# A change to a kernel

A Trainium2 kernel in raw Bass. Each change is traced through the code before it is run; then its result is given, and at the end why.

## The inputs

From the reference program:

~~~python
D_MODEL = 2048
BATCH = 1
SEQ = 256
DEPTH = 1
CHUNK = 64
PLE_DIM = 256
DN_HEADS = 16
DN_HEAD_DIM = 128
DN_WIDTH = DN_HEADS * DN_HEAD_DIM
SHORT_CONV = 4
CONV_CH = D_MODEL
CONV_KERNEL = 31
N_BRANCHES = 2
EPS = 1e-6
IN_SIZES = (3 * DN_WIDTH,
            DN_WIDTH,
            DN_HEADS,
            DN_HEADS,
            2 * CONV_CH,
            CONV_CH,
            N_BRANCHES * D_MODEL)
IN_COLS = sum(IN_SIZES)
N_HEADS = 16
QK_NOPE_DIM = 128
ROPE_DIM = 64
V_HEAD_DIM = 128
Q_LORA_RANK = 512
KV_LORA_RANK = 512
MLA_WIDTH = N_HEADS * V_HEAD_DIM
CONV_WIDTH = D_MODEL
CONV_K = 3
ROPE_THETA = 10000.0
RMS_EPS = 1e-6
BLOCK_Q = 128
IN_SPLIT = [
    Q_LORA_RANK,
    KV_LORA_RANK,
    ROPE_DIM,
    MLA_WIDTH,
    CONV_WIDTH,
    CONV_WIDTH,
    CONV_WIDTH,
    CONV_WIDTH,
    D_MODEL,
    D_MODEL,
]
IN_TOTAL = sum(IN_SPLIT)
_drawn_inputs = setup_inputs
def setup_inputs(seed=0):
    out = dict(first_inputs(seed))
    for name, value in second_inputs(seed + 1).items():
        if name != "x":
            out[name + "_2"] = value
    return out
def setup_inputs(seed=0):
    import zlib
    import numpy as np
    out = dict(_drawn_inputs(seed))
    spreads = {}
    factors = {'b_gate': 8.0,
     'b_dw': 2.892,
     'ln_b': 6.536,
     'pre_norm_g_2': 2.822,
     'q_a_norm_g_2': 8.0,
     'kv_a_norm_g_2': 8.0,
     'post_norm_g_2': 5.432}
    for name, (base, spread) in spreads.items():
        noise = np.random.default_rng([zlib.crc32(name.encode()), seed]).standard_normal(out[name].shape)
        drawn = base * np.exp(spread * noise) if base else spread * noise
        out[name] = __import__('jax').numpy.asarray(drawn.astype(out[name].dtype))
    for name, factor in factors.items():
        out[name] = (out[name] * factor).astype(out[name].dtype)
    return out
~~~

## The kernel

This version passes the check below. Parts that the changes do not touch are left out, as marked.

~~~python
from contextlib import ExitStack
import concourse.bass as bass
from concourse import mybir
ALU = mybir.AluOpType
ACT = mybir.ActivationFunctionType
AX = mybir.AxisListType
F32 = mybir.dt.float32
F32R = mybir.dt.float32r
I32 = mybir.dt.int32
P = 128
TOK = 256
TT = TOK // P
D = 2048
KT = D // P
NB = 512
NJ = D // NB
CT = NB // P
# ... lines 18 to 27 left out
HEADS, DK = 16, 128
SEQ_CHUNK = 64
GH = 4
TAPS = 31
LEVELS = 5
NCH = TOK // SEQ_CHUNK
SCAN = 2 * (NCH - 1)
CHUNK_ROWS = [slice(c * SEQ_CHUNK, (c + 1) * SEQ_CHUNK) for c in range(TOK // 2 // SEQ_CHUNK)]
SHORT = 4
PLE = 256
C_QKV = 0
C_Z = 3 * D
C_BA = C_Z + D
C_GLU = C_BA + 2 * HEADS
C_ZB = C_GLU + 2 * D
C_GATE = C_ZB + D
# ... lines 44 to 53 left out
C2_CIN = C2_ZM + D
C2_BG = C2_CIN + D
C2_CG = C2_BG + D
C2_ZC = C2_CG + D
C2_GM = C2_ZC + D
C2_GC = C2_GM + D
# ... lines 60 to 65 left out
N_ROWS = R_SC + 3 * SHORT
SQ_X, SQ_LN, SQ_MIX, SQ_PLE, SQ_X2, SQ_OUT = range(1, 7)
RSTD_X, RSTD_LN, RSTD_MIX, RSTD_PLE, RSTD_X2, RSTD_QA, RSTD_KV, RSTD_OUT = range(1, 9)
OP_HT, OP_X1, OP_H2, OP_LAT = 0, NJ, 2 * NJ, 3 * NJ
OP_M, OP_ATTN, OP_Y = 0, NJ, 2 * NJ
ROWS_X = TT
ROWS_PLE = ROWS_X + TT * NJ
TANH_ZB, TANH_Z, TANH_PLE, TANH_ZC, TANH_ZM = 0, NJ, 2 * NJ, 3 * NJ, 4 * NJ
MASK_IDENT, MASK_TRI, MASK_LVL, MASK_CAUSAL = range(1, 5)
# ... lines 75 to 81 stand in the diff
SLOTS = SLOT_SC + 2
AT_ROWS2 = N_ROWS % ROW_SLOT * KT
R2_QA, R2_KV, R2_DN, N_ROWS2 = 0, 4, 8, 9
# ... lines 85 to 92 stand in the diff
        self.kn, self.hn, self.bn = len(halves), sum(n for n, _ in halves), blocks
def plan():
    full = (2, HALF)
    order = [
        ("GLU0", 1, [full] * 4, 1),
        ("BA", 1, [(1, KT * 2 * HEADS)], 0),
# ... lines 99 to 109 left out
        ("KR", 1, [(1, KT * ROPE)], 0),
# ... lines 111 to 119 left out
    for name, iters, chunks, blocks in order:
        phases[name] = Phase(k, len(halves), b, iters, chunks, blocks)
        for _ in range(iters):
# ... lines 123 to 129 left out
class Chain:
    def __init__(self, eng, sem):
        self.eng, self.sem, self.n = eng, sem, 0
    def inc(self, ins):
        ins.then_inc(self.sem, 1)
        self.n += 1
# ... lines 136 to 141 left out
    def step(self):
        self.eng.sem_inc(self.sem, 1)
# ... lines 144 to 150 left out
def build_layer(nc, t, out):
# ... lines 152 to 154 left out
    def sem(name):
        if name not in sems:
            sems[name] = ctx.enter_context(nc.semaphore(name))
        return sems[name]
# ... lines 159 to 176 left out
    with ctx:
# ... lines 178 to 185 left out
        ones_mean = sb("ones_mean", [P, P])
# ... lines 187 to 209 left out
        with ExitStack() as st:
# ... lines 211 to 236 left out
            szT = s1("szT", [P, KT, TOK])
            lnsq = s1("lnsq", [P, CT, TOK])
            lnt = s1("lnt", [P, CT, TOK])
            luh, lul = s1("luh", [P, CT, TOK], F32R), s1("lul", [P, CT, TOK], F32R)
            var = s1("var", [P, TT])
            rows = s1("rows", [P, TOK])
            rdiag = s1("rdiag", [P, TT, P])
        with ExitStack() as st:
            s1 = lambda n, shape, dt=F32: sb(n, shape, dt, st)
            praw = s1("praw", [P, TT, NB])
            cpad = s1("cpad", [P, GH, SHORT - 1 + TOK])
            cy = s1("cy", [P, GH, TOK])
# ... lines 249 to 254 left out
            wq4 = s1("wq4", [P, 3, GH, SHORT])
# ... lines 256 to 315 left out
        X = ctx.enter_context(nc.psum_tensor("aux", [P, 4, NB], F32))
# ... lines 317 to 319 left out
        def used(ph, hl, i=0):
            return HL + ph.h0 + hl + 1 + i * ph.hn
        def freed(ph, bl, i=0):
# ... lines 323 to 325 left out
        def _(sp):
# ... lines 327 to 342 left out
            def rows(src):
                return src.rearrange("r (k c) -> (r k) c", c=P)
            def place(r, n):
                slot, at = divmod(r * KT, P)
                return crow[at:at + n * KT, slot]
            for r, name in ((R_GPRE, "g_pre"), (R_LNG, "ln_g"), (R_LNB, "ln_b")):
                sp.dma_start(place(r, 1), rows(t[name])).then_inc(sem("gains_rows_landed"), 16)
            sp.dma_start(place(R_GPRE2, 1), rows(t["pre_norm_g_2"].rearrange("(a n) -> a n", a=1))).then_inc(sem("gains_rows_landed"), 16)
            sp.dma_start(place(R_CW2, TAPS2), rows(t["conv_w_2"])).then_inc(sem("gains_rows_landed"), 16)
# ... lines 352 to 355 left out
            sp.dma_start(place(R_BDW, 1), rows(t["b_dw"])).then_inc(sem("rows_landed"), 16)
# ... lines 357 to 410 left out
        def _(pool):
# ... lines 412 to 416 left out
            pool.sem_inc(sem("mask_ready"), 1)
            c.link(g.memset(neg_half[:], -0.5))
            def rsqrt(dst, src, scale, ready, value, post=None, half=None, square=None):
                pool.wait_ge(ready, value)
                n = src.shape[-1]
                c.link(g.tensor_scalar(dst, src, scale, EPS, ALU.mult, ALU.add))
                c.link(g.tensor_tensor(dst, dst, neg_half[:, 0:1].to_broadcast([P, n]), ALU.pow))
                if post is not None:
                    c.link(g.tensor_scalar(dst, dst, post, None, ALU.mult))
                if half is not None:
                    c.inc(g.tensor_scalar(half, dst, 0.5, None, ALU.mult))
                    c.link(g.tensor_tensor(square, dst, dst, ALU.mult))
                pool.sem_inc(sem("rstd_ready"), 1)
            rsqrt(stat[:, 2:4], stat[:, 0:2], 1.0 / D, sem("square_ready"), SQ_X)
# ... lines 431 to 435 left out
            for m in (same, tri_incl, strict_lo):
# ... lines 437 to 440 left out
                c.link(g.affine_select(out=v, in_=v, compare_op=ALU.is_ge, fill=0.0, base=SEQ_CHUNK - 1,
                                       pattern=[[SEQ_CHUNK, P // SEQ_CHUNK], [0, SEQ_CHUNK]], channel_multiplier=-1))
# ... lines 443 to 447 left out
            for n in range(2):
                c.link(g.memset(half_ones[n * SEQ_CHUNK:(n + 1) * SEQ_CHUNK, n, :], 1.0))
            c.link(g.memset(ones_mean[:], 1.0 / D))
            pool.sem_inc(sem("mask_ready"), 1)
# ... lines 452 to 464 left out
            for rows_ in CHUNK_ROWS:
# ... lines 466 to 470 left out
            pool.sem_inc(sem("mask_ready"), 1)
            def bias(i):
                pool.dma_start(bgt[:, 0, :], t["b_gate"][0, bass.ds(i * NB, NB)].partition_broadcast(P)).then_inc(sem("bias_landed"), 16)
                pool.dma_start(bgt[:, 1, :], t["b_gate"][0, bass.ds(i * NB + D, NB)].partition_broadcast(P)).then_inc(sem("bias_landed"), 16)
# ... lines 475 to 478 left out
                                   tile[:].rearrange("p t n -> p (t n)")).then_inc(sem("gate_out"), 16)
            bias(0)
            c.restart()
            with pool.Fori(0, PH["GLU"].iters) as i:
                gates_out(i)
# ... lines 484 to 493 stand in the diff
            def inverse_norm(i, dst, src, n, post):
                pool.wait_ge(sem("qk_square"), i * 2 + (n + 1))
                c.step()
                c.link(g.tensor_scalar(dcol[:, dst], dcol[:, src], 0.25, EPS, ALU.mult, ALU.add))
# ... lines 498 to 508 left out
            def columns_k(i, first):
                heads = bass.ds(i * GH, GH)
                inverse_norm(i, 2, 9, 1, 0.5)
                if not first:
                    pool.wait_ge(sem("scan_ready"), i * SCAN)
                    c.step()
                c.link(g.tensor_copy(degl[:], egl[:, :, :, heads]))
                pool.sem_inc(sem("cols_ready"), 1)
            def delta_norm(d):
                pool.wait_ge(sem("o_square"), d + 1)
                c.step()
                c.link(g.tensor_scalar(dcol[:, 10], dcol[:, 11], 1.0 / DK, EPS, ALU.mult, ALU.add))
                c.link(g.tensor_tensor(dcol[:, 10], dcol[:, 10], neg_half[:, 0:1].to_broadcast([P, TT, GH]), ALU.pow))
                pool.sem_inc(sem("o_rstd"), 1)
# ... lines 523 to 528 left out
            def reload(src, dst, ph, i, q):
                pool.wait_ge(w_used, used(ph, ph.hn - 7 + 2 * q, i))
                for n, r in enumerate(dst):
                    pool.dma_start(r[:, CT * q:CT * (q + 1), :].rearrange("p a b -> p (a b)"), src[n, q]).then_inc(sem(f"operand_landed{q}"), 16)
            ln_out(0)
            ln_out(1)
# ... lines 535 to 541 left out
            pool.sem_inc(sem("zeros_ready"), 1)
# ... lines 543 to 586 left out
            for j in range(NJ):
# ... lines 588 to 590 left out
                if j == 1:
                    rsqrt(stat[:, 6:8], stat[:, 4:6], 1.0 / D, sem("square_ready"), SQ_MIX)
            rsqrt(stat[:, 10:12], stat[:, 8:10], 0.25 / D, sem("square_ready"), SQ_PLE, post=0.5)
            pool.wait_ge(sem("op_ready"), OP_H2 - OP_X1 + NJ)
            pool.dma_start(tok(x2_dram), mix[:]).then_inc(sem("x2_out"), 16)
            rsqrt(stat[:, 14:16], stat[:, 12:14], 1.0 / D, sem("square_ready"), SQ_X2, half=stat[:, 40:42], square=stat[:, 42:44])
# ... lines 597 to 600 left out
            pool.sem_inc(sem("mask_ready"), 1)
            rsqrt(stat[:, 48:50], stat[:, 44:46], 1.0 / LORA, acc_free[0], freed(PH["QA"], 0))
            rsqrt(stat[:, 50:52], stat[:, 46:48], 1.0 / LORA, acc_free[1], freed(PH["KVA"], 0))
            pool.sem_inc(sem("ost_free"), 1)
            pool.sem_inc(sem("ct_free"), 1)
            c.restart()
            with pool.Fori(0, NJ) as i:
# ... lines 608 to 611 left out
                pool.sem_inc(sem("ost_free"), 1)
# ... lines 613 to 618 left out
                pool.sem_inc(sem("ct_free"), 1)
# ... lines 620 to 630 left out
            rsqrt(stat[:, 62:64], stat[:, 60:62], 1.0 / D, sem("square_ready"), SQ_OUT)
        @block.scalar
        def _(act):
            c = Chain(act, sem("act_order"))
            A = nc.scalar.activation
            def split(h, i=0, hn=0, kn=0):
# ... lines 637 to 641 left out
                nc.scalar.copy(w_hi[:, h % HL, 0:n], raw[:, k % RAW, x * HALF:x * HALF + n]).then_inc(hi_ready, 1)
            def ahead(ph, hl, i=0):
                split(ph.h0 + hl + LEAD, i, ph.hn, ph.kn)
            def sig(ins, name, value):
                ins.then_inc(sem(name), 1)
                act.wait_ge(sem(name), value)
# ... lines 648 to 650 left out
            def x_scaled(q):
                A(xt[:, 0, q * NB:(q + 1) * NB], xt[:, 0, q * NB:(q + 1) * NB], ACT.Copy, scale=stat[:, 2:3]).then_inc(sem("xn0_ready"), 1)
            def stationary_hi(dst, kt, bank, scale_col, tr_sem, tr_value, hi_sem, hi_value):
                act.wait_ge(tr_sem, tr_value)
                c.inc(A(dst[:, kt], X[:, bank, 0:TOK], ACT.Copy, scale=scale_col[0]))
                sig(A(dst[:, kt + 1], X[:, bank, TOK:2 * TOK], ACT.Copy, scale=scale_col[1]), hi_sem, hi_value)
# ... lines 657 to 668 left out
            def decays_softplus():
# ... lines 670 to 674 left out
                act.sem_inc(sem("table_ready"), 1)
            def decays_exp():
                act.wait_ge(sem("small_done"), SMALL_DECAYS)
# ... lines 678 to 680 left out
                act.sem_inc(sem("table_ready"), 1)
            def decays_kend():
                act.wait_ge(sem("prep_ready"), PREP_KEND)
                c.link(A(kend[:], kend[:], ACT.Exp))
                act.sem_inc(sem("table_ready"), 1)
            def rope_sines():
# ... lines 687 to 689 left out
                act.sem_inc(sem("table_ready"), 1)
# ... lines 691 to 763 left out
            def szT_copy(j):
                act.wait_ge(sem("zT_tr"), j + 1)
                for q in range(2):
                    sig(A(szT[:, j * CT + 2 * q:j * CT + 2 * q + 2], X[:, 2 + q].rearrange("p (a b) -> p a b", a=2), ACT.Copy, scale=0.25),
                        "szT_ready", 2 * j + q + 1)
            def z_steps(hl):
                if at_block(hl, 0) is not None:
                    z_block(at_block(hl, 0))
                if at_block(hl, 3) is not None:
                    szT_copy(at_block(hl, 3))
            for hl in range(ph.hn):
# ... lines 775 to 782 stand in the diff
                for n, (evac, _, pad, (_, conv_end), silu, back) in enumerate(OWN):
                    if hl == back + 1 and n < 2:
                        dst = (qtok, ktok)[n]
                        act.wait_ge(sem("tok_tr"), i * 3 + (n + 1))
                        if not first:
                            act.wait_ge(sem(("qT_tr", "kT_tr")[n]), i * 2)
                        c.inc(nc.scalar.copy(dst[:, 0].rearrange("p h d -> p (h d)"), X[:, 2]))
                        sig(nc.scalar.copy(dst[:, 1].rearrange("p h d -> p (h d)"), X[:, 3]), "tok_ready", i * 2 + (n + 1))
                        sig(A(cy[:].rearrange("p h n -> p (h n)"), dst[:].rearrange("p t h d -> p (t h d)"), ACT.Square),
                            "qk_sq", i * 2 + (n + 1))
                for n, (evac, _, pad, (_, conv_end), silu, back) in enumerate(OWN):
                    if hl == evac:
                        if n or not first:
                            act.wait_ge(sem("ch_tr"), i * 3 + n)
                        act.wait_ge(w_used, used(ph, 8 * n + 7, i))
                        for x in range(TT):
                            nc.scalar.copy(praw[:, x], acc[:, n % 2, x]).then_inc(acc_free[n % 2], 1)
                    if hl == pad:
                        act.wait_ge(sem("ch_tr"), i * 3 + (n + 1))
                        act.wait_ge(sem("conv4_done"), i * 3 + (n + 1))
                        b = OWN_BANKS[n]
                        c.inc(nc.scalar.copy(cpad[:, 0:2, SHORT - 1:], X[:, b].rearrange("p (a b) -> p a b", a=2)))
                        sig(nc.scalar.copy(cpad[:, 2:4, SHORT - 1:], X[:, b + 1].rearrange("p (a b) -> p a b", a=2)),
                            "cpad_ready", i * 3 + (n + 1))
                    if hl == silu:
                        act.wait_ge(sem("conv4_done"), i * 3 + (n + 2))
                        if n or not first:
# ... lines 810 to 815 stand in the diff
                for x in range(TT):
                    for h in range(GH):
                        ins = A(vb[:, x, h], X[:, 2 + x, h * DK:(h + 1) * DK], ACT.Copy, scale=dcol[:, 6, x, h:h + 1])
                        if (x, h) != (TT - 1, GH - 1):
                            c.inc(ins)
# ... lines 821 to 823 left out
            def bank_copies(dst, banks, tr, dv, name, per=2, at=0):
                for x in range(TT):
                    act.wait_ge(sem(tr), dv(per, at + x + 1))
                    sig(nc.scalar.copy(dst[:, x].rearrange("p h d -> p (h d)"), X[:, banks[x]]), name, dv(per, at + x + 1))
            def delta(hl, dv):
                if hl == 1:
                    bank_copies(kT, (0, 1), "kT_tr", dv, "kT_ready")
                if hl == 2:
                    act.wait_ge(sem("decay_done"), dv(1, 1))
                    sig(A(decT[:].rearrange("p t h i -> p (t h i)"), X[:, 0], ACT.Exp), "decT_ready", dv(1, 1))
                if hl == 4:
                    bank_copies(qT, (0, 1), "qT_tr", dv, "qT_ready")
                if hl == 5:
                    act.wait_ge(sem("tinv_tr"), dv(1, 1))
                    sig(nc.scalar.copy(tinv[:].rearrange("p t h i -> p (t h i)"), X[:, 2]), "tinv_ready", dv(1, 1))
# ... lines 839 to 841 left out
                if hl in (18, 20, 22, 24):
                    n = (hl - 18) // 2
                    x, rows = n // 2, slice(n % 2 * SEQ_CHUNK, (n % 2 + 1) * SEQ_CHUNK)
                    act.wait_ge(sem("o_done"), dv(4, n + 1))
                    sig(nc.scalar.copy(otok[rows, x].rearrange("p h d -> p (h d)"), X[rows, 1]), "o_ready", dv(4, n + 1))
                if hl == 25:
                    sig(A(osq[:].rearrange("p t h d -> p (t h d)"), otok[:].rearrange("p t h d -> p (t h d)"), ACT.Square), "o_sq", dv(2, 1))
                if hl == 27:
                    act.wait_ge(sem("o_rstd"), dv(1, 1))
                    for x in range(TT):
                        for h in range(GH):
                            ins = A(otok[:, x, h], otok[:, x, h], ACT.Copy, scale=dcol[:, 10, x, h:h + 1])
                            if (x, h) != (TT - 1, GH - 1):
                                c.inc(ins)
                    sig(ins, "o_sq", dv(2, 2))
                if hl == 30:
                    act.wait_ge(sem("oT_tr"), dv(1, 1))
                    for q in range(2):
# ... lines 860 to 872 stand in the diff
                        ins = A(lnsq[:, a], y[:, kt], ACT.Identity, scale=pc[:, kt, R_LNG:R_LNG + 1], bias=pc[:, kt, R_LNB:R_LNB + 1])
                    else:
                        ins = A(lnt[:, a], y[:, kt], ACT.Tanh, scale=lnh[:, kt, 0:1], bias=lnh[:, kt, 1:2])
                    ins.then_inc(sem("ln_value"), 1)
            def ln_square(q, tile):
                act.wait_ge(sem("ln_centered"), q + 1)
                if q >= 2:
                    act.wait_ge(sem("ln_sq_used"), q - 1)
                sig(A(tile[:].rearrange("p a b -> p (a b)"), y[:, CT * q:CT * (q + 1)].rearrange("p a b -> p (a b)"), ACT.Square), "ln_sq", q + 1)
            for hl in range(ph.hn):
                ahead(ph, hl)
# ... lines 884 to 904 stand in the diff
            c.restart()
            with act.Fori(1, NJ) as i:
                dv = lambda per, n: i * per + (n - per)
                for hl in range(ph.hn):
                    ahead(ph, hl, i)
                    delta(hl, dv)
                    own(ph, hl, i, False)
# ... lines 912 to 919 left out
            def transposed_hi(banks, dst, tr, tr_value, name, value, scale):
                act.wait_ge(sem(tr), tr_value)
                for q in range(2):
                    sig(A(dst(q), X[:, banks[q]].rearrange("p (a b) -> p a b", a=2), ACT.Copy, scale=scale), name, value - 1 + q)
# ... lines 924 to 931 left out
            def evac_square(dst, ssq, scratch, ph, bl, i, scale=lambda x: 1.0):
                s = (ph.b0 + bl) % 2
                act.wait_ge(w_used, used(ph, 8 * bl + 7, i))
                for x in range(TT):
                    c.link(A(dst(x), acc[:, s, x], ACT.Copy, scale=scale(x)))
                for x in range(TT):
                    A(scratch(x), dst(x), ACT.Square, accum_out=ssq(x)).then_inc(acc_free[s], 1)
                act.wait_ge(acc_free[s], freed(ph, bl, i))
            act.wait_ge(sem("small_done"), SMALL_P)
            sig(nc.scalar.copy(pTh[:].rearrange("p a b -> p (a b)"), X[:, 2]), "p_hi", 1)
# ... lines 942 to 953 left out
            for hl in range(ph.hn):
                ahead(ph, hl)
                if hl % 2:
                    act.wait_ge(w_used, used(ph, hl))
                    for s in range(2):
                        for x in range(TT):
                            nc.scalar.copy(e[:, x, (hl - 1 + s) * NB:(hl + s) * NB], acc[:, s, x]).then_inc(acc_free[s], 1)
            def stationary_block(dst, j, base, scale=lambda kt: 1.0):
                act.wait_ge(sem("op_tr"), base - OP_X1 + j + 1)
                bank0 = 2 * (j % 2)
                for q in range(2):
                    for a in range(2):
                        kt = CT * j + 2 * q + a
# ... lines 967 to 1021 left out
            def heads_evac(dst, bl, i, n=NB):
                act.wait_ge(w_used, used(ph, 2 * bl + 1, i))
                for x in range(TT):
                    nc.scalar.copy(dst(x), acc[:, bl % 2, x, 0:n]).then_inc(acc_free[bl % 2], 1)
# ... lines 1026 to 1029 left out
            with act.Fori(0, ph.iters) as i:
                for hl in range(ph.hn):
# ... lines 1032 to 1051 left out
                    if hl == 16:
                        act.wait_ge(w_used, used(ph, 15, i))
                        for x in range(TT):
                            A(cg[:, x], acc[:, 0, x], ACT.Copy, scale=rstd2(x)).then_inc(acc_free[0], 1)
# ... lines 1056 to 1110 left out
        def _(dve):
# ... lines 1112 to 1114 left out
            def sig(ins, name, value):
                ins.then_inc(sem(name), 1)
                dve.wait_ge(sem(name), value)
            def split(h, i=0, hn=0):
# ... lines 1119 to 1122 left out
                V.tensor_tensor(w_lo[:, h % HL, 0:n], raw[:, k % RAW, x * HALF:x * HALF + n],
                                w_hi[:, h % HL, 0:n].bitcast(F32), ALU.subtract).then_inc(lo_ready, 1)
# ... lines 1125 to 1135 left out
            def gated(dst, tanh, s, done, free):
                dve.wait_ge(w_used, done)
                for x in range(TT):
                    V.scalar_tensor_tensor(dst(x), tanh(x), 1.0, acc[:, s, x], ALU.add, ALU.mult).then_inc(acc_free[s], 1)
                dve.wait_ge(acc_free[s], free)
            dve.sem_inc(lo_ready, LO_CREDIT)
            c.inc(V.memset(upad[:, :, 0:TAPS - 1], 0.0))
            c.wait()
            dve.sem_inc(sem("conv_done"), 1)
# ... lines 1145 to 1150 left out
            sig(V.tensor_tensor(stat[:, 0:2], stat[:, 40:42], stat[:, 42:44], ALU.add), "square_ready", SQ_X)
            dve.wait_ge(sem("rows_tr"), TR_GAINS)
            c.link(V.tensor_copy(pc[:, :, R_LNG:R_LNG + N_GAINS], X[:, 3, 0:N_GAINS * KT].rearrange("p (r k) -> p k r", k=KT)))
            dve.sem_inc(sem("prep_ready"), 1)
# ... lines 1155 to 1157 left out
            def rope_angles():
# ... lines 1159 to 1169 left out
                dve.sem_inc(sem("prep_ready"), 1)
# ... lines 1171 to 1175 left out
            def columns():
# ... lines 1177 to 1183 left out
                dve.sem_inc(sem("prep_ready"), 1)
# ... lines 1185 to 1205 left out
            def decays_in():
# ... lines 1207 to 1215 left out
                dve.sem_inc(sem("prep_ready"), 1)
            def decays_log():
# ... lines 1218 to 1222 left out
                dve.sem_inc(sem("prep_ready"), 1)
            def decays_end():
# ... lines 1225 to 1229 left out
                dve.sem_inc(sem("prep_ready"), 1)
# ... lines 1231 to 1235 left out
            def gate_bias(kind, ph, bl, i, value):
                dve.wait_ge(sem("bias_landed"), 32 * value)
                dve.wait_ge(w_used, used(ph, 8 * bl + 7, i))
                for x in range(TT):
                    V.tensor_tensor((gtA, gtB)[kind][:, x], acc[:, kind, x], bgt[:, kind, :], ALU.add).then_inc(acc_free[kind], 1)
# ... lines 1241 to 1272 left out
            with dve.Fori(0, ph.iters) as i:
                steps = [(k, a, i) for k in range(1, TAPS) for a in range(CT)]
                tap.apart = CT
                for hl in range(ph.hn):
# ... lines 1277 to 1285 left out
                    conv_steps(steps, hl, 4, 31)
                c.wait()
                dve.sem_inc(sem("conv_done"), 1)
# ... lines 1289 to 1291 left out
            LAST = NJ - 1
            steps = [(k, a, LAST) for k in range(1, TAPS) for a in range(CT)]
            tap.apart = CT
            for hl in range(ph.hn):
# ... lines 1296 to 1305 left out
                conv_steps(steps, hl, 4, 44)
            gate_bias(1, ph, 1, 0, NJ)
            ph = PH["ZB"]
            def z_gate(j):
                dve.wait_ge(sem("tanh_ready"), TANH_ZB + j + 1)
                gated(lambda x: sz0[:, x], lambda x: th0[:, x], j % 2, used(PH["ZB"], 8 * j + 7), freed(PH["ZB"], j))
# ... lines 1312 to 1321 stand in the diff
                ahead(ph, hl)
                if at_block(hl, 1) is not None:
                    z_gate(at_block(hl, 1))
                conv_steps(steps, 16 + hl, 4, 44)
                if 16 + hl == 44:
                    c.wait()
# ... lines 1328 to 1346 stand in the diff
                                c.inc(V.tensor_scalar(cy[:, h], win, w, None, ALU.mult))
                            else:
                                c.inc(V.scalar_tensor_tensor(cy[:, h], win, w, cy[:, h], ALU.mult, ALU.add))
                    if hl == conv_end:
                        c.wait()
                        dve.sem_inc(sem("conv4_done"), 1)
                    if hl == silu:
                        dve.wait_ge(sem("cth_ready"), i * 3 + (n + 1))
                        sig(V.scalar_tensor_tensor(flat(cth), flat(cth), 1.0, flat(cy), ALU.add, ALU.mult), "s_ready", i * 3 + (n + 1))
                    if hl == back + 2 and n < 2:
                        dve.wait_ge(sem("qk_sq"), i * 2 + (n + 1))
                        sig(V.tensor_reduce(col(8 + n), cy[:].rearrange("p a n -> p (a n)").rearrange("p (m d) -> p m d", d=DK), AX.X, ALU.add),
                            "qk_square", i * 2 + (n + 1))
                if hl == 31:
                    dve.wait_ge(sem("cols_ready"), i + 1)
                    c.link(V.tensor_tensor(th(ktok), th(ktok), over(col(2), DK), ALU.mult))
                    c.link(V.tensor_tensor(th(kb), th(ktok), over(col(3), DK), ALU.mult))
                    dve.sem_inc(sem("kb_ready"), 1)
# ... lines 1365 to 1367 left out
            def delta(hl, dv):
                if hl == 0:
                    sig(V.tensor_tensor(th(gm), rep(tri_c[:], TC2), over(col(7), SEQ_CHUNK), ALU.mult), "gm_ready", dv(1, 1))
# ... lines 1371 to 1381 left out
                if hl == 3:
# ... lines 1383 to 1387 left out
                    sig(V.tensor_tensor(th(uinv), rep(ident_c[:], TC2), th(xs), ALU.subtract), "uinv_ready", dv(1, 1))
# ... lines 1389 to 1396 left out
                for l in range(LEVELS):
# ... lines 1398 to 1400 left out
                    if hl == 7 + 2 * l:
                        dve.wait_ge(sem("ly_done"), dv(LEVELS, l + 1))
                        if l < LEVELS - 1:
# ... lines 1404 to 1407 left out
                            ins = V.tensor_tensor(early(th(tinv)), early(th(tinv)), early(chunks(2)), ALU.subtract)
                        else:
                            for r in CHUNK_ROWS:
                                ins = V.tensor_tensor(th(uwide)[r, :, r], th(uinv)[r], chunks(0)[r], ALU.subtract)
# ... lines 1412 to 1415 left out
                for n in range(NCH):
                    x, rows = n // 2, slice(n % 2 * SEQ_CHUNK, (n % 2 + 1) * SEQ_CHUNK)
                    if hl == 17 + 2 * n and n:
                        dve.wait_ge(sem("scan_done"), dv(SCAN, 2 * n))
                        v = us[rows, x].rearrange("p h d -> p (h d)")
                        sig(V.tensor_tensor(v, v, X[rows, 0], ALU.subtract), "scan_ready", dv(SCAN, 2 * n))
                    if hl == 18 + 2 * n and n < NCH - 1:
# ... lines 1423 to 1425 left out
                        else:
                            for h in range(GH):
                                ins = V.scalar_tensor_tensor(state[:, h], state[:, h], degl[:, x, n % 2, h:h + 1],
                                                             X[:, 0, h * DK:(h + 1) * DK], ALU.mult, ALU.add)
# ... lines 1430 to 1433 left out
                if hl == 25:
                    dve.wait_ge(sem("o_sq"), dv(2, 1))
                    sig(V.tensor_reduce(col(11), th(osq), AX.X, ALU.add), "o_square", dv(1, 1))
# ... lines 1437 to 1439 left out
                if hl == 31:
                    for q in range(2):
                        dve.wait_ge(sem("oT_hi"), dv(2, q + 1))
                        sig(V.scalar_tensor_tensor(ol[:, 2 * q:2 * q + 2], X[:, q].rearrange("p (a b) -> p a b", a=2), pc2[:, R2_DN:R2_DN + 1],
                                                   oh[:, 2 * q:2 * q + 2].bitcast(F32), ALU.mult, ALU.subtract), "oT_lo", dv(2, q + 1))
            dve.wait_ge(sem("gate_out"), 32 * NJ)
            dve.wait_ge(sem("mask_ready"), MASK_LVL)
            c.link(V.memset(cpad[:, :, 0:SHORT - 1], 0.0))
            dve.sem_inc(sem("conv4_done"), 1)
# ... lines 1449 to 1462 stand in the diff
                        c.inc(V.tensor_scalar(rdiag[:, x], ident[:], var[:, x:x + 1], float(D), ALU.mult, ALU.mult))
                    c.wait()
                    dve.sem_inc(sem("rdiag_ready"), 1)
                if hl in LN_NORM:
                    ln_norm(LN_NORM.index(hl))
# ... lines 1468 to 1478 stand in the diff
                dv = lambda per, n: i * per + (n - per)
                for hl in range(ph.hn):
                    ahead(ph, hl, i)
                    delta(hl, dv)
                    own(ph, hl, i)
# ... lines 1484 to 1487 left out
            def branch_b(j):
# ... lines 1489 to 1491 left out
                dve.sem_inc(sem("gy_ready"), 1)
# ... lines 1493 to 1498 left out
            def merge(j):
# ... lines 1500 to 1502 left out
                sig(V.tensor_tensor(mtmp, mtmp, gy[:, :, j * NB:(j + 1) * NB], ALU.add), "m_ready", OP_M + j + 1)
            def merged_lo(hi, lo, j, base):
                for q in range(2):
                    dve.wait_ge(sem("m_hi"), 2 * (base + j) + q + 1)
                    kt = slice(CT * j + 2 * q, CT * j + 2 * q + 2)
                    sig(V.scalar_tensor_tensor(lo[:, kt], X[:, q].rearrange("p (a b) -> p a b", a=2), 0.5,
                                               hi[:, kt].bitcast(F32), ALU.mult, ALU.subtract), "m_lo", 2 * (base + j) + q + 1)
# ... lines 1510 to 1517 left out
            sig(V.tensor_tensor(flat(pTl), X[:, 2], flat(pTh).bitcast(F32), ALU.subtract), "p_lo", 1)
# ... lines 1519 to 1534 left out
            sig(V.tensor_reduce(stat[:, 4:6], squares(16), AX.X, ALU.add), "square_ready", SQ_MIX)
# ... lines 1536 to 1555 left out
            def ple(j):
                js = slice(j * NB, (j + 1) * NB)
                dve.wait_ge(sem("tanh_ready"), TANH_PLE + j + 1)
                for x in range(TT):
                    V.scalar_tensor_tensor(e[:, x, js], pth[:, x], 1.0, e[:, x, js], ALU.add, ALU.mult).then_inc(acc_free[j % 2], 1)
                dve.wait_ge(acc_free[j % 2], freed(ph, j))
                dve.sem_inc(sem("ple_gated"), 1)
# ... lines 1563 to 1577 left out
            sig(V.tensor_reduce(stat[:, 8:10], squares(24), AX.X, ALU.add), "square_ready", SQ_PLE)
# ... lines 1579 to 1608 left out
                    sig(V.tensor_reduce(stat[:, 12:14], squares(32), AX.X, ALU.add), "square_ready", SQ_X2)
# ... lines 1610 to 1640 left out
            with dve.Fori(0, ph.iters) as i:
                for hl in range(ph.hn):
# ... lines 1643 to 1645 left out
                    if hl == 5:
# ... lines 1647 to 1651 left out
                        dve.sem_inc(sem("qr_ready"), 1)
# ... lines 1653 to 1675 left out
                    if hl in (27, 28):
                        dve.wait_ge(sem("u2_ready"), i + 1)
                        steps = [(k, a) for k in range(TAPS2) for a in range(CT)]
# ... lines 1679 to 1696 left out
                dve.sem_inc(sem("c_ready"), 1)
# ... lines 1698 to 1754 left out
            sig(V.tensor_reduce(stat[:, 60:62], squares(52), AX.X, ALU.add), "square_ready", SQ_OUT)
# ... lines 1756 to 1763 left out
        def _(pe):
            T = nc.tensor
            r1, r2 = (r1h, r1l), (r2h, r2l)
            def gemm(ph, hl, i, ops, kt0, bl, start, stop, n=NB, off=0, kts=2):
# ... lines 1768 to 1772 left out
                for k in range(kts):
                    at = slice(k * NB + off, k * NB + off + n)
# ... lines 1775 to 1803 left out
            pe.sem_inc(w_used, HL)
# ... lines 1805 to 1807 left out
            T.transpose(X[:, 3, 0:n], crow[0:n, SLOT_GAINS], ident[0:n, 0:n]).then_inc(sem("rows_tr"), 1)
# ... lines 1809 to 1819 left out
            def rows_transposed():
# ... lines 1821 to 1825 left out
                T.transpose(X[:, 1, P:P + n], crow[0:n, SLOT_SC + 1], ident[0:n, 0:n]).then_inc(sem("rows_tr"), 1)
            def log_decays():
                pe.wait_ge(sem("mask_ready"), MASK_TRI)
                pe.wait_ge(sem("prep_ready"), PREP_GLOG)
                for x in range(TT):
                    T.matmul(X[:, 3, 64 + x * HEADS:64 + (x + 1) * HEADS], tri_incl[:], glog[:, x], start=True, stop=True)
                    T.matmul(X[:, 3, 96 + x * HEADS:96 + (x + 1) * HEADS], same[:], glog[:, x], start=True, stop=True)
                    for n in range(2):
                        at = 128 + (2 * x + n) * HEADS
                        ins = T.matmul(X[:, 3, at:at + HEADS], half_ones[:, n, :], glog[:, x], start=True, stop=True)
                ins.then_inc(sem("small_done"), 1)
# ... lines 1837 to 1842 left out
            for hl in range(ph.hn):
                pe.wait_ge(sem("op_lo"), 2 * OP_HT + hl + 1)
                model_half(ph, hl, 0, r1)
                if hl + 2 < KT // 2:
# ... lines 1847 to 1862 left out
                    if hl == 2:
                        u_transposed(ph, i)
            ph = PH["GT3"]
            for hl in range(ph.hn):
                model_half(ph, hl, 0, r1)
# ... lines 1868 to 1873 stand in the diff
            for hl in range(ph.hn):
                model_half(ph, hl, 0, r1)
                if at_block(hl, 2) is not None:
                    z_transposed(at_block(hl, 2))
# ... lines 1878 to 1885 stand in the diff
                    if hl == to_channels:
                        pe.wait_ge(acc_free[n % 2], freed(ph, n, i))
                        if n == 1:
                            pe.wait_ge(sem("tok_ready"), i * 2 + 1)
                        channels_first(cols(praw), OWN_BANKS[n]).then_inc(sem("ch_tr"), 1)
                    if hl == back:
                        pe.wait_ge(sem("s_ready"), i * 3 + (n + 1))
                        pf = cth[:].rearrange("p a b -> p (a b)")
                        for x in range(TT):
                            for h in range(GH):
                                ins = T.transpose(X[:, 2 + x, h * DK:(h + 1) * DK], pf[:, h * TOK + x * P:h * TOK + (x + 1) * P], ident[:])
                        ins.then_inc(sem("tok_tr"), 1)
            PAIRS = [(x, h) for x in range(TT) for h in range(GH)]
            def per_chunk(bank, lhsT, rhs):
                for m, (x, h) in enumerate(PAIRS):
                    for r in CHUNK_ROWS:
                        ins = T.matmul(X[r, bank, m * SEQ_CHUNK:(m + 1) * SEQ_CHUNK], lhsT(x, h, r), rhs(x, h, r), start=True, stop=True)
# ... lines 1903 to 1907 left out
            def per_head_tr(bank, src, name=None):
                for x, h in PAIRS:
                    ins = T.transpose(X[:, bank + x, h * P:(h + 1) * P], src[:, x, h], ident[:])
# ... lines 1911 to 1913 left out
            def delta(hl, dv, i=None):
# ... lines 1915 to 1919 left out
                if hl == 1:
                    pe.wait_ge(sem("kT_ready"), dv(2, 2))
                    pe.wait_ge(sem("gm_ready"), dv(1, 1))
                    T.matmul(X[:, 0], strict_lo[:], gm[:].rearrange("p t h i -> p (t h i)"), start=True, stop=True).then_inc(sem("decay_done"), 1)
# ... lines 1924 to 1954 left out
                if hl == 15:
                    pe.wait_ge(sem("inv_ready"), dv(LEVELS, LEVELS))
                    pe.wait_ge(sem("k_scaled"), dv(1, 1))
                    for x, h in PAIRS:
                        ins = T.matmul(X[:, x, h * P:(h + 1) * P], uwide[:, x, h], vb[:, x, h], start=True, stop=True)
                        if h == GH - 1:
                            ins.then_inc(sem("uw_done"), 1)
                    for x, h in PAIRS:
                        ins = T.matmul(X[:, 2 + x, h * P:(h + 1) * P], kbe[:, x, h], uwide[:, x, h], start=True, stop=True)
                        if h == GH - 1:
                            ins.then_inc(sem("uw_done"), 1)
                for n in range(NCH):
                    x, rows = n // 2, slice(n % 2 * SEQ_CHUNK, (n % 2 + 1) * SEQ_CHUNK)
                    hs = [slice(h * DK, (h + 1) * DK) for h in range(GH)]
                    if hl == 16 + 2 * n and n:
                        pe.wait_ge(sem("scan_ready"), dv(SCAN, 2 * n - 1))
                        for h in range(GH):
                            ins = T.matmul(X[:, 0, hs[h]], wT[:, x, h], state[:, h], start=True, stop=True)
                        ins.then_inc(sem("scan_done"), 1)
                    if hl == 17 + 2 * n:
# ... lines 1975 to 1979 left out
                        for h in range(GH):
                            if n:
                                T.matmul(X[:, 1, hs[h]], qdT[:, x, h], state[:, h], start=True, stop=False)
                            ins = T.matmul(X[:, 1, hs[h]], qkT[:, x, h], us[:, x, h], start=n == 0, stop=True)
                        ins.then_inc(sem("o_done"), 1)
                        if n < NCH - 1:
                            for h in range(GH):
                                ins = T.matmul(X[:, 0, hs[h]], ke[rows, x, h], us[rows, x, h], start=True, stop=True)
# ... lines 1988 to 1990 left out
                    channels_first(lambda x, a: otok[:, x, a], 0).then_inc(sem("oT_tr"), 1)
            for hl in range(ph.hn):
                model_half(ph, hl, 0, r1)
                if hl == 2:
                    z_transposed(NJ - 1)
# ... lines 1996 to 2006 stand in the diff
                        ins = T.matmul(X[:, 1, x * P:(x + 1) * P], ones_mean[:], rdiag[:, x], start=True, stop=True)
                    ins.then_inc(sem("small_done"), 1)
                own(ph, hl, 0)
            for i in range(1, NJ):
                dv = lambda per, n: (i - 1) * per + n
                for hl in range(ph.hn):
# ... lines 2013 to 2019 left out
                    own(ph, hl, i)
# ... lines 2021 to 2039 left out
            for a in range(PLE // P):
                for x in range(TT):
                    ins = T.transpose(X[:, 2, a * TOK + x * P:a * TOK + (x + 1) * P], ptok[:, x, a * P:(a + 1) * P], ident[:])
            ins.then_inc(sem("small_done"), 1)
# ... lines 2044 to 2052 left out
            for hl in range(ph.hn):
                n, kt = divmod(hl, 2)
# ... lines 2055 to 2215 left out
~~~

## The check

Each version is built for the chip and then run in the instruction-level simulator with its race detector on. The run must end, and the outputs must be finite and agree with the reference within bounds. A version can fail by a data race, a semaphore race, a deadlock, NaN or inf, wrong values, a read of memory that it has not written, or a refusal by the build. The simulator fills memory that was never written with NaN and refuses most reads of bytes that still belong to an earlier tile.

## Change 1, to the kernel above

~~~diff
--- before.py
+++ after.py
@@ -75,7 +75,7 @@
 PREP_GPRE, PREP_NARROW, PREP_BA, PREP_PC, PREP_GLOG, PREP_KEND, PREP_ANGLE = range(1, 8)
 TABLE_SOFTPLUS, TABLE_EXP, TABLE_KEND, TABLE_SIN = range(1, 5)
 TR_GAINS, TR_NARROW, TR_ROWS = range(1, 4)
-SMALL_DECAYS, SMALL_MEAN, SMALL_RSTD, SMALL_P = range(1, 5)
+SMALL_DECAYS, SMALL_SUM, SMALL_MEAN, SMALL_RSTD, SMALL_P = range(1, 6)
 ROW_SLOT = P // KT
 SLOT_GAINS, SLOT_SC = R_LNG // ROW_SLOT, R_SC // ROW_SLOT
 N_GAINS = R_CW2 + 3 - R_LNG
@@ -85,8 +85,10 @@
 OWN = ((8, 9, 10, (11, 14), 15, 16), (16, 18, 19, (20, 22), 23, 24), (24, 25, 26, (27, 29), 30, 31))
 OWN_BANKS = (2, 2, 0)
 LN_MEAN = 29
-LN_NORM = (6, 7, 8, 9)
-LN_VALUE, LN_SILU, LN_SPLIT = (7, 12, 17, 22), (11, 16, 21, 26), (13, 18, 23, 28)
+LN_NORM = (5, 6, 7, 8)
+LN_VALUE = lambda step: 6 + step * 14 // 16
+LN_SILU, LN_GATE, LN_HI, LN_LO = (9, 15, 17, 21), (10, 16, 19, 23), (11, 17, 20, 24), (12, 18, 20, 24)
+PARTS = 64 / D
 class Phase:
     def __init__(self, k0, h0, b0, iters, halves, blocks):
         self.k0, self.h0, self.b0, self.iters = k0, h0, b0, iters
@@ -484,10 +486,8 @@
                 pool.wait_ge(sem("gate_out"), 32 * i + 32)
                 bias(i + 1)
             gates_out(3)
-            rsqrt(var[:], var[:], 1.0, sem("square_ready"), SQ_LN)
+            rsqrt(var[:], var[:], 1.0 / PARTS, sem("square_ready"), SQ_LN)
             def ln_out(q):
-                pool.wait_ge(sem("ln_silu"), q + 1)
-                g.tensor_tensor(lnt[:], lnt[:], szT[:, CT * q:CT * (q + 1)], ALU.mult).then_inc(sem("ln_out"), 1)
                 pool.wait_ge(sem("ln_lo"), q + 1)
                 for n, tile in ((0, luh), (1, lul)):
                     pool.dma_start(uT_dram[n, q], tile[:].rearrange("p a b -> p (a b)")).then_inc(sem("uT_out"), 16)
@@ -775,8 +775,11 @@
                 ahead(ph, hl)
                 z_steps(hl)
                 if hl == LN_MEAN + 1:
+                    act.wait_ge(sem("small_done"), SMALL_SUM)
+                    sig(nc.scalar.copy(rows[:], X[:, 0, 0:TOK]), "rows_ready", 1)
+                if hl == LN_MEAN + 2:
                     act.wait_ge(sem("small_done"), SMALL_MEAN)
-                    sig(nc.scalar.copy(rows[:], X[:, 0, 0:TOK]), "rows_ready", 1)
+                    sig(A(rows[:], X[:, 1, 0:TOK], ACT.Copy, scale=1.0 / PARTS), "rows_ready", 2)
             def z_steps_end(hl):
                 z_steps(PH["ZB"].hn + hl)
             def own(ph, hl, i, first):
@@ -810,6 +813,17 @@
                             act.wait_ge(sem("tok_tr"), i * 3 + n)
                         sig(A(cth[:].rearrange("p t n -> p (t n)"), cy[:].rearrange("p h n -> p (h n)"), ACT.Tanh, scale=0.5),
                             "cth_ready", i * 3 + (n + 1))
+            def first_taps(hl):
+                for n, (_, _, _, (conv, _), _, _) in enumerate(OWN):
+                    if hl == conv - 1:
+                        act.wait_ge(sem("wq_ready"), 1)
+                        if n:
+                            act.wait_ge(sem("qk_square"), n)
+                        for h in range(GH):
+                            ins = A(cy[:, h], cpad[:, h, 0:TOK], ACT.Copy, scale=wq4[:, n, h, 0:1])
+                            if h < GH - 1:
+                                c.inc(ins)
+                        sig(ins, "tap0_ready", n + 1)
             def values(i):
                 act.wait_ge(sem("tok_tr"), i * 3 + 3)
                 act.wait_ge(sem("cols_ready"), i + 1)
@@ -860,13 +874,12 @@
                         sig(A(oh[:, 2 * q:2 * q + 2], X[:, q].rearrange("p (a b) -> p a b", a=2), ACT.Copy, scale=pc2[:, R2_DN:R2_DN + 1]),
                             "oT_hi", dv(2, q + 1))
             ph = PH["QKVZ"]
-            def ln_value(q, n):
+            def ln_value(step):
+                q, n = divmod(step, 4)
                 if n == 0:
                     act.wait_ge(sem("ln_norm"), q + 1)
                     if q:
                         act.wait_ge(sem("ln_silu"), q)
-                if n == 2 and q:
-                    act.wait_ge(sem("ln_lo"), q)
                 for a in (2 * n % CT, 2 * n % CT + 1):
                     kt = CT * q + a
                     if n < 2:
@@ -884,21 +897,25 @@
                 if hl < 4:
                     z_steps_end(hl)
                 own(ph, hl, 0, True)
+                first_taps(hl)
                 if hl < 2:
                     ln_square(2 * hl, lnsq)
                     ln_square(2 * hl + 1, lnt)
+                if hl == 2:
+                    act.wait_ge(sem("ln_sq_used"), NJ)
+                    sig(nc.scalar.copy(lnt[:, 0], X[:, 0, 0:TOK]), "ln_sq", NJ + 1)
                 if hl == 5:
                     act.wait_ge(sem("small_done"), SMALL_RSTD)
-                    sig(nc.scalar.copy(rows[:], X[:, 1, 0:TOK]), "rows_ready", 2)
-                if hl in LN_SPLIT:
-                    q = LN_SPLIT.index(hl)
+                    sig(nc.scalar.copy(rows[:], X[:, 1, 0:TOK]), "rows_ready", 3)
+                if hl in LN_HI:
+                    q = LN_HI.index(hl)
                     act.wait_ge(sem("ln_out"), q + 1)
                     if q:
                         act.wait_ge(sem("uT_out"), 32 * q)
-                    sig(nc.scalar.copy(luh[:].rearrange("p a b -> p (a b)"), lnt[:].rearrange("p a b -> p (a b)")), "ln_hi", q + 1)
-                for q, at in enumerate(LN_VALUE):
-                    if at <= hl < at + 4:
-                        ln_value(q, hl - at)
+                    sig(nc.scalar.copy(luh[:].rearrange("p a b -> p (a b)"), y[:, CT * q:CT * (q + 1)].rearrange("p a b -> p (a b)")), "ln_hi", q + 1)
+                for step in range(4 * NJ):
+                    if hl == LN_VALUE(step):
+                        ln_value(step)
             values(0)
             z_tanh(ph, 0)
             act.wait_ge(sem("uT_out"), 32 * NJ)
@@ -1312,10 +1329,10 @@
             q4 = lambda tile, q: tile[:, CT * q:CT * (q + 1)]
             row4 = rep(rows[:], CT)
             def ln_centered(q):
-                dve.wait_ge(sem("rows_ready"), 1)
+                dve.wait_ge(sem("rows_ready"), 2)
                 V.tensor_tensor(q4(y, q), q4(y, q), row4, ALU.subtract).then_inc(sem("ln_centered"), 1)
             def ln_norm(q):
-                dve.wait_ge(sem("rows_ready"), 2)
+                dve.wait_ge(sem("rows_ready"), 3)
                 dve.wait_ge(sem("ln_centered"), NJ)
                 V.tensor_tensor(q4(y, q), q4(y, q), row4, ALU.mult).then_inc(sem("ln_norm"), 1)
             for hl in range(ph.hn):
@@ -1328,19 +1345,22 @@
                     dve.sem_inc(sem("conv_done"), 1)
                 if hl == LN_MEAN + 2:
                     ln_centered(0)
-                    ln_centered(1)
             c.restart()
             ph = PH["QKVZ"]
-            def own(ph, hl, i):
+            def own(ph, hl, i, tap0=0):
                 if hl == 0:
                     for n in range(3):
                         c.link(V.tensor_copy(wq4[:, n], pc[:, bass.ds(i * GH, GH), R_SC + n:N_ROWS:3]))
+                    if tap0:
+                        dve.sem_inc(sem("wq_ready"), 1)
                 for n, (_, _, _, (conv, conv_end), silu, back) in enumerate(OWN):
                     if hl == conv:
                         dve.wait_ge(sem("cpad_ready"), i * 3 + (n + 1))
+                        if tap0:
+                            dve.wait_ge(sem("tap0_ready"), n + 1)
                     if conv <= hl <= conv_end:
-                        steps, m = [(k, h) for k in range(SHORT) for h in range(GH)], conv_end - conv + 1
-                        for k, h in steps[16 * (hl - conv) // m:16 * (hl - conv + 1) // m]:
+                        steps, m = [(k, h) for k in range(tap0, SHORT) for h in range(GH)], conv_end - conv + 1
+                        for k, h in steps[len(steps) * (hl - conv) // m:len(steps) * (hl - conv + 1) // m]:
                             c.wait(GH - 1)
                             win, w = cpad[:, h, k:k + TOK], wq4[:, n, h, k:k + 1]
                             if k == 0:
@@ -1449,14 +1469,15 @@
             for hl in range(ph.hn):
                 ahead(ph, hl)
                 if hl == 0:
+                    ln_centered(1)
                     ln_centered(2)
                     ln_centered(3)
                 if hl == 1:
                     z_gate(NJ - 1)
-                own(ph, hl, 0)
-                if hl == 2:
-                    dve.wait_ge(sem("ln_sq_used"), NJ)
-                    sig(V.tensor_copy(var[:], X[:, 0:TT, 0]), "square_ready", SQ_LN)
+                own(ph, hl, 0, 1)
+                if hl == 3:
+                    dve.wait_ge(sem("ln_sq_used"), NJ + 1)
+                    sig(V.tensor_copy(var[:], X[:, 0:TT, TOK]), "square_ready", SQ_LN)
                 if hl == 4:
                     dve.wait_ge(sem("rstd_ready"), RSTD_LN)
                     for x in range(TT):
@@ -1468,11 +1489,14 @@
                 if hl in LN_SILU:
                     q = LN_SILU.index(hl)
                     dve.wait_ge(sem("ln_value"), 2 * CT * (q + 1))
-                    sig(V.scalar_tensor_tensor(lnt[:], lnt[:], 1.0, lnsq[:], ALU.add, ALU.mult), "ln_silu", q + 1)
-                if hl in LN_SPLIT:
-                    q = LN_SPLIT.index(hl)
+                    sig(V.scalar_tensor_tensor(q4(y, q), lnt[:], 1.0, lnsq[:], ALU.add, ALU.mult), "ln_silu", q + 1)
+                if hl in LN_GATE:
+                    q = LN_GATE.index(hl)
+                    sig(V.tensor_tensor(q4(y, q), q4(y, q), q4(szT, q), ALU.mult), "ln_out", q + 1)
+                if hl in LN_LO:
+                    q = LN_LO.index(hl)
                     dve.wait_ge(sem("ln_hi"), q + 1)
-                    sig(V.tensor_tensor(lul[:], lnt[:], luh[:].bitcast(F32), ALU.subtract), "ln_lo", q + 1)
+                    sig(V.tensor_tensor(lul[:], q4(y, q), luh[:].bitcast(F32), ALU.subtract), "ln_lo", q + 1)
             z_silu(ph, 0)
             c.restart()
             with dve.Fori(1, NJ) as i:
@@ -1868,6 +1892,9 @@
                 if hl == 2:
                     u_transposed(ph, 0)
             ph = PH["ZB"]
+            def part_sums(tile, kt):
+                r = CHUNK_ROWS[kt % 2]
+                return T.matmul(X[r, 0, 0:TOK], ones_mean[:, 0:SEQ_CHUNK], tile, start=kt < 2, stop=kt >= KT - 2)
             def z_transposed(j):
                 pe.wait_ge(acc_free[j % 2], freed(PH["ZB"], j))
                 channels_first(cols(sz0), 2).then_inc(sem("zT_tr"), 1)
@@ -1878,8 +1905,11 @@
                 if hl == LN_MEAN:
                     pe.wait_ge(sem("conv_done"), NJ + 1)
                     for kt in range(KT):
-                        ins = T.matmul(X[:, 0, 0:TOK], ones_mean[:], y[:, kt], start=kt == 0, stop=kt == KT - 1)
+                        ins = part_sums(y[:, kt], kt)
                     ins.then_inc(sem("small_done"), 1)
+                if hl == LN_MEAN + 1:
+                    pe.wait_ge(sem("rows_ready"), 1)
+                    T.matmul(X[:, 1, 0:TOK], ones_mean[:], rows[:], start=True, stop=True).then_inc(sem("small_done"), 1)
             ph = PH["QKVZ"]
             def own(ph, hl, i):
                 for n, (_, to_channels, _, _, _, back) in enumerate(OWN):
@@ -1996,11 +2026,14 @@
                 if hl < 2:
                     for q, tile in ((2 * hl, lnsq), (2 * hl + 1, lnt)):
                         pe.wait_ge(sem("ln_sq"), q + 1)
-                        for x in range(TT):
-                            for a in range(CT):
-                                ins = T.matmul(X[:, x, 0:1], tile[:, a, x * P:(x + 1) * P], ones_mean[:, 0:1],
-                                               start=q == 0 and a == 0, stop=q == NJ - 1 and a == CT - 1)
+                        for a in range(CT):
+                            ins = part_sums(tile[:, a], CT * q + a)
                         ins.then_inc(sem("ln_sq_used"), 1)
+                if hl == 2:
+                    pe.wait_ge(sem("ln_sq"), NJ + 1)
+                    for x in range(TT):
+                        ins = T.matmul(X[:, x, TOK:TOK + 1], lnt[:, 0, x * P:(x + 1) * P], ones_mean[:, 0:1], start=True, stop=True)
+                    ins.then_inc(sem("ln_sq_used"), 1)
                 if hl == 4:
                     pe.wait_ge(sem("rdiag_ready"), 1)
                     for x in range(TT):
~~~

### Trace

1. Hunks in diff order.
 - Constants: `small_done` gains SMALL_SUM; its order becomes DECAYS 1, SUM 2, MEAN 3, RSTD 4, P 5. LN_NORM moves to (5,6,7,8). LN_VALUE becomes `6 + step*14//16`. LN_SILU is (9,15,17,21), LN_GATE (10,16,19,23), LN_HI (11,17,20,24), LN_LO (12,18,20,24). PARTS = 64/2048 = 1/32.
 - Pool: the rsqrt scale is 1/PARTS; the gate multiply leaves `ln_out`, and the `ln_silu` wait goes with it.
 - Scalar, ZB: `rows` is filled twice, from bank 0 and then from bank 1.
 - Scalar, QKVZ: `first_taps` writes `cy`; `ln_value(step)` loses the `ln_lo` wait; `lnt[:, 0]` takes a copy of bank 0; `luh` comes from `y`.
 - Vector: `rows_ready` values become 2 and 3; `ln_centered(1)` moves to QKVZ hl 0; `own` takes tap0; `var` reads column TOK of banks 0 and 1; silu and gate write `y`; `lul` comes from `y`.
 - Tensor: `part_sums` into rows 0–63 or 64–127 of bank 0, with small closing matmuls into banks 0 and 1.

2. Arithmetic of the mean. Does splitting by row halves keep the scale? `part_sums` takes `ones_mean[:, 0:64]`, so even kt land in rows 0–63 and odd kt in rows 64–127, each equal to its sum/D. `T.matmul(X[:, 1, 0:TOK], ones_mean[:], rows[:])` gives 64·(even+odd)/D = mean/32, and `scale=1.0 / PARTS` restores the mean. For the variance, the column is 64·var/D, and the pool's `1.0 / PARTS` restores it before EPS is added. The values agree.

3. Accumulation bits. `start=kt < 2` starts kt 0 on rows 0–63 and kt 1 on rows 64–127. By the Trainium skill's PSUM page, a starting matmul clears bits over the bank times the quadrants it writes. The two starts touch different quadrants, so neither clears the other's sum. The later `start=True` at column TOK comes after the row sums have been copied out (`ln_sq` NJ+1), and it clears bits, not data.

4. `rows` and banks 0/1 in ZB. The scalar copy at hl 30 waits on SMALL_SUM = 2; the tensor matmul at hl 30 waits on `rows_ready` 1; the overwrite at hl 31 waits on SMALL_MEAN = 3, which that matmul raises. Vector `ln_centered(0)` at hl 31 waits on `rows_ready` 2. The chain is write, read, write, read with a semaphore at each link.

5. `first_taps`. It runs at hl 10, 19 and 26.
 - `wq_ready` 1 comes from vector hl 0.
 - At hl 19 the wait `qk_square` 1 is met by the vector's reduce at hl 18 (`back + 2`), fed by the scalar Square at hl 17.
 - At hl 26 the wait `qk_square` 2 is met by the reduce at hl 26, fed by the Square at hl 25, already behind the scalar queue.
 - The vector reads `cy` after `tap0_ready` n+1. The scalar operations finish in FIFO order, as the PSUM page says of these queues.

 No cycle appears here. How the race detector treats the three earlier `c.inc` writes is less clear; it does not decide the verdict.

6. The value steps, run by hand. `step*14//16` for steps 0..15 is 0,0,1,2 | 3,4,5,6 | 7,7,8,9 | 10,11,12,13. Adding 6:
 - q=0 runs at hl 6,6,7,8.
 - q=1 runs at hl 9,10,11,12.
 - q=2 runs at hl 13,13,14,15.
 - q=3 runs at hl 16,17,18,19.

 With n == 0 and q > 0 the scalar queue executes `act.wait_ge(sem("ln_silu"), q)`.

7. q=1, scalar hl 9: the wait is `ln_silu` 1. The vector raises it at hl 9 after `ln_value` reaches 8, and the eight values of q=0 end at scalar hl 8. Vector `own` at hl 9 waits on nothing, since conv starts at 11. This link is met.

8. q=2, scalar hl 13, step 8: the wait is `ln_silu` 2. Its only increment is the vector's `sig(V.scalar_tensor_tensor(q4(y, q), ...), "ln_silu", q + 1)` with q = 1, placed at `LN_SILU[1]` = 15. Can the vector reach that line while the scalar queue stands at hl 13? In the vector loop, `own(ph, hl, 0, 1)` comes before `if hl in LN_SILU`. At hl 15, `own` meets `if hl == silu` for n=0 (OWN[0] has silu 15) and executes `dve.wait_ge(sem("cth_ready"), i * 3 + (n + 1))`, that is `cth_ready` ≥ 1.

9. Who raises `cth_ready` to 1? The scalar's `own` does, under `if hl == silu`, with its Tanh signalled as `"cth_ready", i * 3 + (n + 1)`. That is at scalar hl 15, two trips past the wait in step 8. So the scalar at hl 13 needs `ln_silu` 2, which sits behind the vector's `cth_ready` wait at hl 15, which needs scalar hl 15. A head start of two trips on the vector would not help, because the wait inside `own` stands in front of the silu.

10. Could `cth_ready` carry a credit? The scalar's `sig` waits for the same value 1 after its own first increment, so the printed count has none; a credit exists only on `conv4_done`. Could q=2's wait be met by an earlier increment? `ln_silu` is raised only under `hl in LN_SILU`, at 9 and then 15, so it stands at 1. The replaced constants had q=2 values from hl 17 and silu for q=1 at hl 16, which ran in order.

11. Remaining places, briefly.
 - q=3 at scalar hl 16 needs `ln_silu` 3 from vector hl 17. Vector `own` at 16 and 17 has no wait on the scalar, so that depends only on how far ahead the splits run, and those lines are left out.
 - `LN_HI` at scalar hl 11 needs `ln_out` 1 from vector hl 10, raised after silu at 9.
 - In the gate, `q4(y, q)` in place on the vector follows the `sig` wait of silu, so the read-after-write has its semaphore.
 - Removal of the `ln_lo` wait before `lnt` is overwritten is covered, because `lul` now reads `y`, not `lnt`.
 - The pool's `lnt` write is gone, so no reader of `lnt` is left there.

12. Weighing. The cycle in steps 8 and 9 is fixed by program order on two in-order queues and holds on every schedule; step 5 leaves only a minor doubt about detector bookkeeping. Forecast: the scalar queue stops at QKVZ hl 13 on `ln_silu` ≥ 2, the vector queue stops at hl 15 on `cth_ready` ≥ 1, and the run should not end.

Verdict before the run: it deadlocks (chance of passing: 4 in 100).

### Result

The version deadlocked.

~~~text
DeadlockException: Deadlock detected!
simulate(): machine quiescent with 48 timeline(s) still parked — deadlock:
  core 0 I-1093: parked on SemWait { wait: SyncWait { sync_type: semaphore, id: 124, ant_name: Some("ln_lo"), wait_mode: sem_ge_imm, wait_value: Some(2), wait_reg: None }, receive_overhead_ns: 8 }
  core 0 I-17521: parked on SemWait { wait: SyncWait { sync_type: semaphore, id: 105, ant_name: Some("lo_ready"), wait_mode: sem_ge_reg, wait_value: None, wait_reg: Some("SP_tmp_371") }, receive_overhead_ns: 0 }
  core 0 I-2173: parked on SemWait { wait: SyncWait { sync_type: semaphore, id: 176, ant_name: Some("ln_silu"), wait_mode: sem_ge_imm, wait_value: Some(2), wait_reg: None }, receive_overhead_ns: 8 }
  core 0 I-5330: parked on SemWait { wait: SyncWait { sync_type: semaphore, id: 104, ant_name: Some("hi_ready"), wait_mode: sem_ge_imm, wait_value: Some(179), wait_reg: None }, receive_overhead_ns: 7 }
[cut]
~~~

## Trying a fix

Steps 8 and 9 found it: the scalar queue's `ln_silu` ≥ 2 at hl 13 needs vector hl 15, behind `cth_ready`. I-2173 shows that wait. `ln_lo` ≥ 2 (I-1093) is the pool's; `hi_ready` ≥ 179 (I-5330) is likely the vector's split. The list is cut. Step 11's hl 16 against 17 is the same slip; each silu must come no later than the next value step.

~~~diff
--- before.py
+++ after.py
@@ -88,5 +88,5 @@
 LN_NORM = (5, 6, 7, 8)
 LN_VALUE = lambda step: 6 + step * 14 // 16
-LN_SILU, LN_GATE, LN_HI, LN_LO = (9, 15, 17, 21), (10, 16, 19, 23), (11, 17, 20, 24), (12, 18, 20, 24)
+LN_SILU, LN_GATE, LN_HI, LN_LO = (9, 13, 16, 21), (10, 16, 19, 23), (11, 17, 20, 24), (12, 18, 20, 24)
 PARTS = 64 / D
 class Phase:
~~~

The values of q=1 end at scalar hl 12 and those of q=2 at 15, so silus at vector hl 13 and 16 have their inputs and release the value steps at 13 and 16. That is the pattern of hl 9, which the run got past. Gates still follow their silus. The main risk is the scalar's wait for `uT_out` 96 at hl 24: the pool's left-out order might put a wait for `qk_square` 2, raised at vector hl 26, before that output. Chance of passing: 72 in 100.

The patched version passed the check.

The pass confirms that moving two silus ended the deadlock; the patched version was not run on a chip. It also shows that the feared `uT_out` wait does not block. The patch cures the fault and keeps every part of the change. It gives up only slack: at vector hl 13 and 16 the silu follows its last value step by one trip. The 16 was not tested alone, so the fix's words "the same slip" are not shown for hl 16 against 17. Its "must come no later" is also stricter than the rule, which lets a silu stand in a later trip if the vector needs nothing that the scalar issues after its wait. That `hi_ready` belongs to the vector stays a guess at left-out lines.

## Why change 1 failed

The rule comes from the code: on an in-order queue, a wait must not stand ahead of instructions that its own increment needs. Before the change, the value steps of each later block began one trip after the silu they wait for, so the scalar had already issued what the vector needed to get there.

The Trainium skill's PSUM page calls the scalar and vector queues strict FIFO, so a chip would hang too (not run).

The trace in hindsight. Steps 8 and 9 decided it, and they hold.

Step 12's "the vector queue stops at hl 15 on `cth_ready` ≥ 1" is likely false: the shown part parks a wait on `hi_ready` 179, which would fit the `ahead` of hl 14. The message is cut and names no engine.

Step 11 left q=3 open: scalar hl 16 against vector hl 17, which likely needs the scalar's later split. That rests on left-out lines, and the run stopped earlier. The patched version has that silu at 16, so its pass does not test the order 16 against 17.

Step 5's doubt about `c.inc` is settled by the pass for the checker only.

Step 10's "a credit exists only on `conv4_done`" is too wide: the printed code also raises `lo_ready`, `w_used` and `conv_done` ahead of their loops. No printed line does so for `cth_ready`, so the step's conclusion stands.

To carry over. When a change moves steps between trips of two engines' loops, write for each wait the trip that waits and the trip that increments. Then check that the incrementing engine, up to its increment, needs nothing, split work included, that the waiting engine issues after its wait.
